# A change to a kernel

A Trainium2 kernel in Tile for eight cores. Each change is traced through the code before it is run; then its result is given, and at the end why.

## The inputs

From the reference program:

~~~python
D_MODEL = 1024
BATCH = 1
SEQ = 1024
DEPTH = 1
N_META = 16
ROPE_THETA = 10000.0
EPS = 1e-6
BLOCK_Q = 128
MLA_HEADS = 8
MLA_Q_RANK = 256
MLA_KV_RANK = 128
MLA_NOPE_DIM = 64
MLA_ROPE_DIM = 32
MLA_QK_DIM = MLA_NOPE_DIM + MLA_ROPE_DIM
MLA_V_DIM = 64
DSA_HEADS = 8
DSA_HEAD_DIM = 64
IDX_HEADS = 8
IDX_DIM = 64
TOPK_MAX = 256
MIX_WIDTH = MLA_HEADS * MLA_V_DIM + DSA_HEADS * DSA_HEAD_DIM
IN_SIZES = (MLA_Q_RANK, MLA_KV_RANK, MLA_ROPE_DIM,
            DSA_HEADS * DSA_HEAD_DIM, DSA_HEADS * DSA_HEAD_DIM, DSA_HEADS * DSA_HEAD_DIM,
            IDX_HEADS * IDX_DIM, IDX_DIM, IDX_HEADS)
C_IN = sum(IN_SIZES)
D_FF_RAW = -(-8 * D_MODEL // 3)
D_FF = -(-D_FF_RAW // 256) * 256
kernel_name = 'hybrid_mla_dsa_meta_layer'
_drawn_inputs = setup_float32
def setup_float32(seed: int = 0) -> dict:
    key = jax.random.key(0)
    ks = jax.random.split(key, 16)
    f32 = jnp.float32
    def w(k, shape, fan_in):
        return jax.random.normal(k, shape, f32) * (fan_in ** -0.5)
    def g(k, shape):
        return 1.0 + 0.02 * jax.random.normal(k, shape, f32)
    return {
        'x': jax.random.normal(ks[0], (BATCH, SEQ, D_MODEL), f32),
        'meta_tokens': jax.random.normal(ks[1], (N_META, D_MODEL), f32),
        'attn_norm_g': g(ks[2], (DEPTH, D_MODEL)),
        'w_in': w(ks[3], (DEPTH, D_MODEL, C_IN), D_MODEL),
        'mla_q_norm_g': g(ks[4], (DEPTH, MLA_Q_RANK)),
        'w_uq': w(ks[5], (DEPTH, MLA_Q_RANK, MLA_HEADS * MLA_QK_DIM), MLA_Q_RANK),
        'mla_kv_norm_g': g(ks[6], (DEPTH, MLA_KV_RANK)),
        'w_ukv': w(ks[7], (DEPTH, MLA_KV_RANK, MLA_HEADS * (MLA_NOPE_DIM + MLA_V_DIM)), MLA_KV_RANK),
        'w_o': w(ks[8], (DEPTH, MIX_WIDTH, D_MODEL), MIX_WIDTH),
        'ffn_norm_g': g(ks[9], (DEPTH, D_MODEL)),
        'w_gate': w(ks[10], (DEPTH, D_MODEL, D_FF), D_MODEL),
        'w_up': w(ks[11], (DEPTH, D_MODEL, D_FF), D_MODEL),
        'w_down': w(ks[12], (DEPTH, D_FF, D_MODEL), D_FF),
        'final_norm_g': g(ks[13], (D_MODEL,)),
    }
def setup_float32(seed=0):
    import zlib
    import numpy as np
    out = dict(_drawn_inputs(seed))
    spreads = {}
    factors = {'attn_norm_g': 5.028,
     'mla_q_norm_g': 8.0,
     'mla_kv_norm_g': 8.0,
     'ffn_norm_g': 3.887,
     'final_norm_g': 2.744}
    for name, (base, spread) in spreads.items():
        noise = np.random.default_rng([zlib.crc32(name.encode()), seed]).standard_normal(out[name].shape)
        drawn = base * np.exp(spread * noise) if base else spread * noise
        out[name] = __import__('jax').numpy.asarray(drawn.astype(out[name].dtype))
    for name, factor in factors.items():
        out[name] = (out[name] * factor).astype(out[name].dtype)
    return out
def setup_inputs():
    return {k: jnp.asarray(v).astype(jnp.bfloat16) for k, v in setup_float32(0).items()}
~~~

## The kernel

This version passes the check below.

~~~python
import ml_dtypes
import numpy as np
import concourse.bass as bass
from concourse import mybir
F32 = mybir.dt.float32
BF16 = mybir.dt.bfloat16
F16 = mybir.dt.float16
I32 = mybir.dt.int32
ALU = mybir.AluOpType
AF = mybir.ActivationFunctionType
AX = mybir.AxisListType
NEG = -1.0e30
EPS = 1e-6
NCORE = 8
NROUND = 7
def input_shard_spec():
    return {}
def _tables():
    def cs(pos, half):
        inv = np.power(np.float32(10000.0), -np.arange(half, dtype=np.float32) / np.float32(half)).astype(np.float32)
        ang = (pos.astype(np.float32)[:, None] * inv[None, :]).astype(np.float32).astype(np.float64)
        return np.cos(ang), np.sin(ang)
    def rows(pos):
        c, s = cs(pos, 32)
        c16, s16 = cs(pos, 16)
        return np.concatenate([c, c, -s, s, c16, c16, -s16, s16], axis=1)
    main = np.zeros((NCORE, 128, 320), np.float32)
    for c in range(NCORE):
        main[c, :, :192] = rows(16 + 8 * np.arange(128) + c)
        main[c, :, 192] = c
        main[c, :, 240:248] = np.arange(1, 9)
        sz = [2.0 / 3.0 ** (n + 1) for n in range(NROUND)]
        main[c, :, 256:258] = (1 + sz[0], -(1 + 2 * sz[0]))
        for n in range(NROUND):
            main[c, :, 258 + 2 * n:260 + 2 * n] = (sz[n], -sz[n])
            d = (0.0, sz[n]) if n == NROUND - 1 else (sz[n + 1] - sz[n], 2 * (sz[n] - sz[n + 1]))
            main[c, :, 288 + 2 * n:290 + 2 * n] = d
    meta = np.zeros((128, 256), np.float32)
    for q in range(4):
        meta[32 * q:32 * q + 16, :192] = rows(np.arange(16))
    return main, meta
def kernel(tc, ins, outs):
    nc = tc.nc
    V, S, G, T, SY = nc.vector, nc.scalar, nc.gpsimd, nc.tensor, nc.sync
    x = ins["x"]
    w_in = ins["w_in"][0].rearrange("(k p) c -> p k c", p=128)
    tabs = _tables()
    t_main = nc.inline_tensor(tabs[0], name="tmain")
    t_meta = nc.inline_tensor(tabs[1], name="tmeta")
    t_eyeb = nc.inline_tensor(np.eye(128).astype(ml_dtypes.bfloat16), name="teyeb")
    t_eyeh = nc.inline_tensor(np.eye(128).astype(np.float16), name="teyeh")
    pid = SY.partition_id()
    with (
        tc.sbuf_pool(name="cst", bufs=1) as cst,
        tc.sbuf_pool(name="wt", bufs=1) as wt,
        tc.sbuf_pool(name="wk", bufs=1) as wk,
        tc.sbuf_pool(name="wk2", bufs=2) as wk2,
        tc.sbuf_pool(name="pf4", bufs=3) as pf4,
        tc.sbuf_pool(name="pf2", bufs=6) as pf2,
        tc.sbuf_pool(name="pb2", bufs=4) as pb2,
        tc.sbuf_pool(name="pw", bufs=11) as pw,
        tc.psum_pool(name="psb", bufs=2) as psb,
        tc.psum_pool(name="pss", bufs=2) as pss,
    ):
        def f4(shape, dt=F32):
            return pf4.tile(shape, dt, name="f4", tag="f4")
        def f2(shape, dt=F32):
            return pf2.tile(shape, dt, name="f2", tag="f2")
        def b2(shape, dt=F16):
            return pb2.tile(shape, dt, name="b2", tag="b2")
        def W(shape):
            return pw.tile(shape, BF16, name="W", tag="W")
        def big(dt=F32, n=1024):
            return psb.tile([128, n], dt, name="big", tag="big")
        def sm(dt=F32, n=512):
            return pss.tile([128, n], dt, name="sm", tag="sm")
        def ac(dt=F32, n=512):
            return pss.tile([128, n], dt, name="ac", tag="ac")
        SYNC = mybir.DependencyInfo(mybir.DependencyClass.Sync, mybir.DependencyReason.DATA)
        def gate(dma, after):
            tc.add_manual_dep(dma.ins, after.ins.name, SYNC, reason="queue order")
        xb = cst.tile([128, 1024], BF16, name="xb")
        xmb = f2([16, 1024], BF16)
        tm = cst.tile([128, 320], F32, name="tm")
        tmm = cst.tile([128, 256], F32, name="tmm")
        eyeb = cst.tile([128, 128], BF16, name="eyeb")
        eyeh = cst.tile([128, 128], F16, name="eyeh")
        g8 = cst.tile([8, 128], BF16, name="g8")
        w_ki = wt.tile([128, 8, 72], BF16, name="w_ki")
        w_qi = W([128, 8, 512])
        gkv = cst.tile([128, 128], BF16, name="gkv")
        gq = cst.tile([128, 256], BF16, name="gq")
        w_kvr = wt.tile([128, 8, 160], BF16, name="w_kvr")
        w_cqq = W([128, 3584])
        w_cq = w_cqq[:, 0:2048].rearrange("p (k c) -> p k c", k=8)
        w_uq = w_cqq[:, 2048:3584].rearrange("p (k c) -> p k c", k=2)
        w_ukv = wt.tile([128, 1024], BF16, name="w_ukv")
        SY.dma_start(out=xb[:], in_=x.rearrange("o (i c) d -> (o c) i d", c=8)[bass.ds(pid, 1), :, :].rearrange("o i d -> (o i) d"))
        SY.dma_start(out=w_ki[:], in_=w_in[:, :, 2464:2536])
        S.dma_start(out=eyeb[:], in_=t_eyeb[:, :])
        S.dma_start(out=g8[:], in_=ins["attn_norm_g"][0].rearrange("(k p) -> k p", p=128))
        S.dma_start(out=xmb[:], in_=ins["meta_tokens"][:, :])
        warm = cst.tile([128, 1], F32, name="warm")
        mhalf = cst.tile([128, 1], F32, name="mhalf")
        V.memset(mhalf[:], -0.5)
        S.activation(out=warm[:], in_=mhalf[:], func=AF.Square)
        SY.dma_start(out=tm[:], in_=t_main[bass.ds(pid, 1), :, :].rearrange("o i d -> (o i) d"))
        S.dma_start(out=eyeh[:], in_=t_eyeh[:, :])
        S.dma_start(out=tmm[:], in_=t_meta[:, :])
        SY.dma_start(out=w_qi[:], in_=w_in[:, :, 1952:2464])
        SY.dma_start(out=w_kvr[:], in_=w_in[:, :, 256:416])
        S.dma_start(out=gkv[:], in_=ins["mla_kv_norm_g"][0:1, :].to_broadcast([128, 128]))
        S.dma_start(out=gq[:], in_=ins["mla_q_norm_g"][0:1, :].to_broadcast([128, 256]))
        SY.dma_start(out=w_cq, in_=w_in[:, :, 0:256])
        w_ks, w_vs, w_qs = W([128, 8, 512]), W([128, 8, 512]), W([128, 8, 512])
        gf = cst.tile([128, 1024], BF16, name="gf")
        gfin = cst.tile([128, 1024], BF16, name="gfin")
        junk = wk.tile([128, 1040], BF16, name="junk")
        junk2 = wk.tile([128, 1040], BF16, name="junk2")
        def rstd(dst, ss, n, np_=128):
            V.tensor_scalar(out=dst, in0=ss, scalar1=1.0 / n, scalar2=EPS, op0=ALU.mult, op1=ALU.add)
            G.tensor_tensor(out=dst, in0=dst, in1=mhalf[0:np_, :], op=ALU.pow)
        st = cst.tile([128, 64], F32, name="st")
        stm = cst.tile([16, 16], F32, name="stm")
        uh = wk.tile([128, 8, 144], BF16, name="uh")
        ul = wk.tile([128, 8, 144], BF16, name="ul")
        uf = wk.tile([128, 8, 160], F16, name="uf")
        onesf = cst.tile([128, 128], F32, name="onesf")
        diag = cst.tile([128, 128], F32, name="diag")
        gT = cst.tile([128, 8], F32, name="gT")
        KIV = pw.tile([128, 2, 8, 256], F16, name="KIV", tag="W")
        KI, KV = KIV[:, 0], KIV[:, 1]
        KR = cst.tile([128, 8, 128], F16, name="KR")
        KS = pw.tile([128, 8, 512], F16, name="KS", tag="W")
        VS = W([128, 8, 512])
        w_o = [W([128, 4, 1024]) for _ in range(2)]
        kiM = cst.tile([128, 2, 16], F16, name="kiM")
        kvM = cst.tile([128, 256], F16, name="kvM")
        krM = cst.tile([128, 128], F16, name="krM")
        ksM = cst.tile([128, 4, 16], F16, name="ksM")
        vsM = cst.tile([128, 512], BF16, name="vsM")
        kiL = wk.tile([128, 256], F16, name="kiL")
        kvL = wk.tile([128, 256], F16, name="kvL")
        krL = wk.tile([128, 128], F16, name="krL")
        ksL = wk.tile([128, 512], F16, name="ksL")
        vsL = wk.tile([128, 512], BF16, name="vsL")
        qiT = wk.tile([128, 8, 128], F16, name="qiT", tag="qi2")
        cqT = wk.tile([128, 2, 128], F16, name="cqT")
        qT = wk.tile([128, 4, 8, 32], F16, name="qT")
        qaT = wk.tile([128, 4, 8, 32], F16, name="qaT")
        qsT = wk.tile([128, 4, 4, 2, 32], F16, name="qsT")
        wukT = wk.tile([64, 8, 128], BF16, name="wukT", tag="wk2")
        score = wk.tile([128, 1040], F32, name="score")
        mask = cst.tile([128, 1024], BF16, name="mask")
        sel = cst.tile([128, 4, 4, 32], BF16, name="sel")
        groups = [list(range(8))]
        cc_cm = tc.collective(replica_groups=groups, shared_outs=[KIV[:], KR[:], KS[:], VS[:]], sems=5)
        cc = cc_cm.__enter__()
        ET = mybir.EngineType
        ms = tc.manual_schedule(engines={ET.PE})
        ms.__enter__()
        def send(slot, dst, src, pat="R p f -> S p R f", **kw):
            cc.remote_dma_broadcast_einops(dst, src, remote_sem=cc.sems[slot], repeat=pat, **kw)
            trig = cc.last_trigger
            cc.wait_inc(cc.sems[slot], 16, acquire=[dst])
            return trig
        SHUF = "R (b j) f -> S (R j) b f"
        G.memset(onesf[:], 1.0)
        dio = f4([128, 8, 8, 16], I32)
        G.iota(dio[:], pattern=[[128, 8], [1, 8], [8, 16]], base=0, channel_multiplier=-8)
        G.tensor_copy(sel[:], eyeb[:].rearrange("p (g q) -> p g q", g=4).unsqueeze(2).to_broadcast([128, 4, 4, 32]))
        pg = ac(BF16, 1024)
        T.transpose(pg[:, 0:8], g8[:], eyeb[0:8, 0:8])
        V.tensor_copy(gT[:], pg[:, 0:8])
        tt = f4([128, 8, 128])
        pt = sm(BF16, 1024)
        for k in range(8):
            T.transpose(pt[:, k * 128:(k + 1) * 128], xb[:, k * 128:(k + 1) * 128], eyeb[:])
        ptv = pt[:].rearrange("p (k c) -> p k c", k=8)
        S.activation(out=junk[:, 0:1024], in_=xb[:], func=AF.Square, accum_out=st[:, 0:1])
        for hf in range(2):
            c = slice(hf * 4, hf * 4 + 4)
            V.tensor_tensor(out=tt[:, c], in0=ptv[:, c], in1=gT[:, c].unsqueeze(2).to_broadcast([128, 4, 128]), op=ALU.mult)
            S.copy(out=uh[:, c, 0:128], in_=tt[:, c])
        rstd(st[:, 1:2], st[:, 0:1], 1024)
        for hf in range(2):
            c = slice(hf * 4, hf * 4 + 4)
            V.tensor_tensor(out=ul[:, c, 0:128], in0=tt[:, c], in1=uh[:, c, 0:128], op=ALU.subtract)
        def scaled(src, r, n, lo):
            V.tensor_scalar(out=diag[0:n, 0:n], in0=eyeh[0:n, 0:n], scalar1=r, scalar2=None, op0=ALU.mult)
            pr = ac()
            T.matmul(pr[:, 0:n], lhsT=onesf[0:n, :], rhs=diag[0:n, 0:n], start=True, stop=True)
            V.tensor_tensor(out=uf[:, :, lo:lo + n], in0=src, in1=pr[:, 0:n].unsqueeze(1).to_broadcast([128, 8, n]), op=ALU.mult)
        def proj(ps, w, lo, hi, both=False, meta=False, ks=range(8)):
            m = slice(128, 144) if meta else slice(0, 128)
            us = [uh, ul] if both else [uf]
            for k in ks:
                for j, u in enumerate(us):
                    T.matmul(ps, lhsT=u[:, k, m], rhs=w[:, k, lo:hi], start=(k == 0 and j == 0), stop=(k == 7 and j == len(us) - 1))
        def rope(out, src, nh, d, r, np_=128, tab=None, off=0, eng=None, add=None):
            tab = tm if tab is None else tab
            eng = eng or V
            h = d // 2
            o = off
            cos = tab[0:np_, o:o + d].unsqueeze(1).to_broadcast([np_, nh, d])
            ns = tab[0:np_, o + d:o + d + h].unsqueeze(1).to_broadcast([np_, nh, h])
            ps_ = tab[0:np_, o + d + h:o + 2 * d].unsqueeze(1).to_broadcast([np_, nh, h])
            A = f2([128, 512])
            B = f2([128, 512])
            Av = A[0:np_, 0:nh * d].rearrange("p (n d) -> p n d", n=nh)
            Bv = B[0:np_, 0:nh * d].rearrange("p (n d) -> p n d", n=nh)
            def mul(o_, i_, t_):
                if r is None:
                    eng.tensor_tensor(out=o_, in0=i_, in1=t_, op=ALU.mult)
                else:
                    eng.scalar_tensor_tensor(out=o_, in0=i_, scalar=r, in1=t_, op0=ALU.mult, op1=ALU.mult)
            mul(Av, src, cos)
            mul(Bv[:, :, 0:h], src[:, :, h:d], ns)
            mul(Bv[:, :, h:d], src[:, :, 0:h], ps_)
            (add or eng).tensor_tensor(out=out, in0=Av, in1=Bv, op=ALU.add)
        G.tensor_scalar(out=mask[:], in0=dio[:].rearrange("p a b c -> p (a b c)"), scalar1=tm[:, 192:193], scalar2=NEG, op0=ALU.is_gt, op1=ALU.mult)
        def split_hl(r, np_, eng):
            d = wk2.tile([128, 4, 64], F16, name="kid")
            rb = r[0:np_, :].unsqueeze(1).to_broadcast([np_, 2, 64])
            eng.tensor_copy(d[0:np_, 0:2, :], rb)
            eng.tensor_tensor(out=d[0:np_, 2:4, :], in0=rb, in1=d[0:np_, 0:2, :], op=ALU.subtract)
            return d
        def ki_T(d, np_, dst):
            p2 = sm(F16, 1024)
            dv = d[0:np_].rearrange("p a b -> p (a b)")
            for j in range(2):
                T.transpose(p2[:, j * np_:(j + 1) * np_], dv[:, j * 128:(j + 1) * 128], eyeh[0:np_, 0:np_])
            S.copy(out=dst, in_=p2[:, 0:2 * np_])
        def kv_a(ps, np_, meta, tab, so=2):
            ss = (stm if meta else st)
            S.activation(out=junk[0:np_, 0:128], in_=ps[0:np_, 0:128], func=AF.Square, accum_out=ss[0:np_, so:so + 1])
            kr = wk2.tile([128, 32], F32, name="krs")
            S.copy(out=kr[0:np_, :], in_=ps[0:np_, 128:160])
            r = wk2.tile([128, 32], F16, name="krr")
            rstd(ss[0:np_, so + 1:so + 2], ss[0:np_, so:so + 1], 128, np_)
            rope(r[0:np_, :].unsqueeze(1), kr[0:np_, :].unsqueeze(1), 1, 32, None, np_, tab, 128, eng=G)
            return r
        def kv_b(ps, np_, meta, dr, so=2):
            ss = (stm if meta else st)
            V.scalar_tensor_tensor(out=dr[0:np_, :], in0=ps[0:np_, 0:128], scalar=ss[0:np_, so + 1:so + 2], in1=gkv[0:np_, :], op0=ALU.mult, op1=ALU.mult)
        def kv_T(r, np_, dt, dr):
            p2 = sm(F16, 1024)
            T.transpose(p2[:, 0:np_], dr[0:np_, :], eyeh[0:np_, 0:np_])
            T.transpose(p2[64:96, 128:128 + np_], r[0:np_, :], eyeh[0:np_, 0:np_])
            S.copy(out=dt[:, 0:np_], in_=p2[:, 0:np_])
            S.copy(out=dt[64:96, 128:128 + np_], in_=p2[64:96, 128:128 + np_])
        def qi_rows(pq):
            qr = f2([128, 4, 64])
            rope(qr[:], pq[:, 0:256].rearrange("p (n d) -> p n d", n=4), 4, 64, st[:, 1:2])
            qd = b2([128, 4, 128])
            S.copy(out=qd[:, :, 0:64], in_=qr[:])
            return qr, qd
        def qi_lo(qr, qd):
            V.tensor_tensor(out=qd[:, :, 64:128], in0=qr[:], in1=qd[:, :, 0:64], op=ALU.subtract)
        def qi_T(qd, hf):
            p2 = ac(F16, 1024)
            for h in range(4):
                T.transpose(p2[:, h * 128:(h + 1) * 128], qd[:, h, :], eyeh[:])
            S.copy(out=qiT[:, hf * 4:hf * 4 + 4, :].rearrange("p a b -> p (a b)"), in_=p2[:, 0:512])
        pmt = ac(BF16, 1024)
        for k in range(8):
            T.transpose(pmt[:, k * 16:(k + 1) * 16], xmb[:, k * 128:(k + 1) * 128], eyeb[0:16, 0:16])
        pki = sm()
        proj(pki[:, 0:72], w_ki, 0, 72, both=True)
        kir = wk2.tile([128, 64], F32, name="kir")
        rope(kir[:].unsqueeze(1), pki[:, 0:64].unsqueeze(1), 1, 64, st[:, 1:2])
        kd = split_hl(kir, 128, V)
        V.tensor_scalar(out=st[:, 8:16], in0=pki[:, 64:72], scalar1=(8 ** -0.5) * 0.125, scalar2=st[:, 1:2], op0=ALU.mult, op1=ALU.mult)
        junkm = f2([16, 1024], BF16)
        S.activation(out=junkm[:], in_=xmb[:], func=AF.Square, accum_out=stm[:, 0:1])
        rstd(stm[:, 1:2], stm[:, 0:1], 1024, 16)
        tmt = f2([128, 8, 16])
        V.tensor_tensor(out=tmt[:], in0=pmt[:, 0:128].rearrange("p (k c) -> p k c", k=8), in1=gT[:].unsqueeze(2).to_broadcast([128, 8, 16]), op=ALU.mult)
        V.tensor_copy(uh[:, :, 128:144], tmt[:])
        V.tensor_tensor(out=ul[:, :, 128:144], in0=tmt[:], in1=uh[:, :, 128:144], op=ALU.subtract)
        pq0 = ac()
        proj(pq0[:, 0:256], w_qi, 0, 256, both=True, ks=range(4))
        ki_T(kd, 128, kiL[:])
        s_ki = send(0, KI, kiL[:])
        gate(SY.dma_start(out=w_ukv[:], in_=ins["w_ukv"][0]), s_ki)
        gate(SY.dma_start(out=w_uq, in_=ins["w_uq"][0].rearrange("(k p) c -> p k c", p=128)), s_ki)
        gate(SY.dma_start(out=w_ks[:], in_=w_in[:, :, 928:1440]), s_ki)
        gate(SY.dma_start(out=w_vs[:], in_=w_in[:, :, 1440:1952]), s_ki)
        G.memset(kvL[:], 0.0)
        G.memset(uf[:, :, 144:160], 0.0)
        G.memset(kvM[:], 0.0)
        G.memset(krM[:], 0.0)
        proj(pq0[:, 0:256], w_qi, 0, 256, both=True, ks=range(4, 8))
        qr0, qd0 = qi_rows(pq0)
        qi_lo(qr0, qd0)
        pq1 = sm()
        proj(pq1[:, 0:256], w_qi, 256, 512, both=True, ks=range(4))
        scaled(tt[:], st[:, 1:2], 128, 0)
        proj(pq1[:, 0:256], w_qi, 256, 512, both=True, ks=range(4, 8))
        qi_T(qd0, 0)
        scaled(tmt[:], stm[:, 1:2], 16, 128)
        qr1, qd1 = qi_rows(pq1)
        qi_lo(qr1, qd1)
        G.memset(qT[96:128], 0.0)
        def KB(t, c0):
            return t[:, :, c0:c0 + 128].rearrange("p r (b j) -> p b r j", j=16)
        KIv = [KB(KI, 0), KB(KI, 128)]
        def idx_mm(h):
            pb = big()
            for half in range(2):
                for t in range(2):
                    T.matmul(pb[:, half * 512:(half + 1) * 512], lhsT=qiT[:, h, :], rhs=KIv[t][:, half * 4:half * 4 + 4], start=(t == 0), stop=(t == 1))
            return pb
        def idx_acc(h, pb):
            rl = f4([128, 1024])
            S.activation(out=rl[:], in_=pb[:], func=AF.Relu)
            if h == 0:
                V.tensor_scalar(out=score[:, 0:1024], in0=rl[:], scalar1=st[:, 8:9], scalar2=None, op0=ALU.mult)
            else:
                V.scalar_tensor_tensor(out=score[:, 0:1024], in0=rl[:], scalar=st[:, 8 + h:9 + h], in1=score[:, 0:1024], op0=ALU.mult, op1=ALU.add)
        X = {}
        groups_ff = [(0, 4), (4, 4), (8, 4), (12, 4), (16, 4), (20, 2)]
        wg_d = ins["w_gate"][0].rearrange("(k p) c -> p k c", p=128)
        wu_d = ins["w_up"][0].rearrange("(k p) c -> p k c", p=128)
        wd_d = ins["w_down"][0].rearrange("(k p) c -> p k c", p=128)
        ffw = []
        def ff_load(n, after=None):
            for _ in range(n):
                b0, nb = groups_ff[len(ffw) // 3]
                which = len(ffw) % 3
                if which < 2:
                    t = W([128, 8, 512])
                    d = SY.dma_start(out=t[:, :, 0:nb * 128], in_=(wg_d, wu_d)[which][:, :, b0 * 128:(b0 + nb) * 128])
                else:
                    t = W([128, 4, 1024])
                    d = SY.dma_start(out=t[:, 0:nb, :], in_=wd_d[:, b0:b0 + nb, :])
                if after is not None:
                    gate(d, after)
                ffw.append(t)
        def c0():
            X["pc"] = ac()
            proj(X["pc"][:, 0:256], w_cq, 0, 256)
        def p0():
            S.activation(out=junk[:, 0:256], in_=X["pc"][:, 0:256], func=AF.Square, accum_out=st[:, 4:5])
            rstd(st[:, 5:6], st[:, 4:5], 256)
        def c1():
            X["pkv"] = sm()
            proj(X["pkv"][:, 0:160], w_kvr, 0, 160)
        def p1():
            X["krr"] = kv_a(X["pkv"], 128, False, tm)
            X["cqn"] = wk.tile([128, 256], F16, name="cqn")
            V.scalar_tensor_tensor(out=X["cqn"][:], in0=X["pc"][:, 0:256], scalar=st[:, 5:6], in1=gq[:], op0=ALU.mult, op1=ALU.mult)
        def c2():
            qi_T(qd1, 1)
            X["pki"] = ac()
            proj(X["pki"][0:16, 0:72], w_ki, 0, 72, both=True, meta=True)
        def p2():
            kb(X["pkv"], 128, False, krL)
            X["kis"] = wk2.tile([128, 64], F32, name="kir")
            S.mul(out=X["kis"][0:16, :], in_=X["pki"][0:16, 0:64], mul=stm[:, 1:2])
            kr = wk2.tile([128, 64], F32, name="kirr")
            rope(kr[0:16, :].unsqueeze(1), X["kis"][0:16, :].unsqueeze(1), 1, 64, None, 16, tmm, eng=G)
            X["kdm"] = split_hl(kr, 16, G)
        kb = kv_b
        def c3():
            X["pcq"] = sm(F16, 1024)
            for k in range(2):
                T.transpose(X["pcq"][:, k * 128:(k + 1) * 128], X["cqn"][:, k * 128:(k + 1) * 128], eyeh[:])
        def p3():
            S.copy(out=cqT[:].rearrange("p a b -> p (a b)"), in_=X["pcq"][:, 0:256])
        def c4():
            kv_T(X["krr"], 128, kvL, krL)
            send(1, KV, kvL[:])
            s_kr = send(2, KR[:], krL[:], SHUF, sizes={"b": 8})
            gate(SY.dma_start(out=w_qs[:], in_=w_in[:, :, 416:928]), s_kr)
            for i in range(2):
                gate(SY.dma_start(out=w_o[i][:], in_=ins["w_o"][0].rearrange("(k p) c -> p k c", p=128)[:, 4 * i:4 * i + 4, :]), s_kr)
            gate(SY.dma_start(out=gf[:], in_=ins["ffn_norm_g"][0:1, :].to_broadcast([128, 1024])), s_kr)
            gate(SY.dma_start(out=gfin[:], in_=ins["final_norm_g"].rearrange("(o d) -> o d", o=1).to_broadcast([128, 1024])), s_kr)
            ff_load(2, s_kr)
            X["puk"] = ac(BF16, 1024)
            for h in range(8):
                T.transpose(X["puk"][:, h * 128:(h + 1) * 128], w_ukv[:, h * 128:(h + 1) * 128], eyeb[:])
        def p4():
            S.copy(out=wukT[:].rearrange("p a b -> p (a b)"), in_=X["puk"][0:64, :])
        def c5():
            X["pu"] = []
            for mk, h0, h1 in ((sm, 0, 5), (ac, 5, 8)):
                ps = mk()
                X["pu"].append(ps)
                for k in range(2):
                    T.matmul(ps[:, 0:96 * (h1 - h0)], lhsT=cqT[:, k, :], rhs=w_uq[:, k, 96 * h0:96 * h1], start=(k == 0), stop=(k == 1))
        def p5():
            X["qm"] = wk.tile([128, 8, 96], F16, name="qm")
            for ps, h0, h1 in ((X["pu"][0], 0, 5), (X["pu"][1], 5, 8)):
                v = ps[:, 0:96 * (h1 - h0)].rearrange("p (n d) -> p n d", n=h1 - h0)
                rope(X["qm"][:, h0:h1, 64:96], v[:, :, 64:96], h1 - h0, 32, None, 128, tm, 128)
                S.copy(out=X["qm"][:, h0:h1, 0:64], in_=v[:, :, 0:64])
            ff_load(1)
        def c6():
            ki_T(X["kdm"], 16, kiM[:].rearrange("p a b -> p (a b)"))
            X["pkm"] = sm()
            proj(X["pkm"][0:16, 0:160], w_kvr, 0, 160, meta=True)
        def p6():
            X["krm"] = kv_a(X["pkm"], 16, True, tmm)
        def c7():
            pm = ac()
            for h in range(8):
                for t in range(2):
                    T.matmul(pm[:, h * 16:(h + 1) * 16], lhsT=qiT[:, h, :], rhs=kiM[:, t, :], start=(t == 0), stop=(t == 1))
            rm = wk.tile([128, 8, 16], F32, name="rm")
            S.activation(out=rm[:].rearrange("p a b -> p (a b)"), in_=pm[:, 0:128], func=AF.Relu)
            V.tensor_tensor(out=rm[:], in0=rm[:], in1=st[:, 8:16].unsqueeze(2).to_broadcast([128, 8, 16]), op=ALU.mult)
            V.tensor_reduce(out=score[:, 1024:1040], in_=rm[:].rearrange("p a b -> p b a"), axis=AX.X, op=ALU.add)
            pq = ac(F16, 1024)
            for h in range(8):
                T.transpose(pq[0:96, h * 128:(h + 1) * 128], X["qm"][:, h, :], eyeh[:])
            S.mul(out=qT[0:96], in_=pq[0:96, :].rearrange("p (h g q) -> p g h q", h=8, g=4), mul=96 ** -0.5)
        cpe = [c0, c1, c2, c3, c4, c5, c6, c7]
        cpo = [p0, p1, p2, p3, p4, p5, p6]
        for h in range(8):
            pb = idx_mm(h)
            if h:
                cpo[h - 1]()
            idx_acc(h, pb)
            cpe[h]()
        Pb = []
        for par in range(2):
            row = []
            for g in range(4):
                n = 256 * (g + 1)
                t = wk.tile([128, n + 128], BF16, name=f"P{par}{g}")
                G.memset(t[:, n + 16:n + 128], 0.0)
                row.append(t)
            Pb.append(row)
        G.memset(qsT[:], 0.0)
        G.memset(vsM[:], 0.0)
        sm_t = cst.tile([128, 128], F32, name="smt")
        oT = wk.tile([128, 8, 128], BF16, name="oT", tag="qi2")
        oc = wk.tile([128, 8, 128], BF16, name="oc", tag="wk2")
        dmask = cst.tile([128, 1040], BF16, name="dmask")
        KVa, KVr = KB(KV, 0), KB(KV, 128)
        KSv = [KB(KS, 128 * a) for a in range(4)]
        def chunks(g):
            return [(0, 2 * g + 2)] if g < 2 else [(0, 4), (4, 2 * g + 2)]
        def mla_q(hg, g):
            return (t[:, g, 4 * hg:4 * hg + 4, :].rearrange("p h q -> p (h q)") for t in (qaT, qT))
        def mla_s(ps, hg, g):
            qa, qr_ = mla_q(hg, g)
            for b0, b1 in chunks(g):
                o = ps[:, 128 * b0:128 * b1]
                T.matmul(o, lhsT=qa, rhs=KVa[:, b0:b1], start=True, stop=False)
                T.matmul(o, lhsT=qr_, rhs=KVr[:, b0:b1], start=False, stop=True)
            c = slice(256 * g, 256 * g + 256)
            T.matmul(ps[:, c], lhsT=sel[:, g].rearrange("p h q -> p (h q)"), rhs=mask[:, c], start=False, stop=True, skip_group_check=True)
        def mla_m(o, hg, g):
            qa, qr_ = mla_q(hg, g)
            T.matmul(o, lhsT=qa, rhs=kvM[:, 0:16], start=True, stop=False)
            T.matmul(o, lhsT=qr_, rhs=kvM[:, 128:144], start=False, stop=True)
        def mla_pv(t):
            p, pT, nb = ac(), t["pT"], t["nb"]
            for i in range(nb):
                T.matmul(p[:, 0:128], lhsT=pT[:, i, :], rhs=KR[:, i, :] if i < nb - 1 else krM[:], start=(i == 0), stop=(i == nb - 1))
            t["od"] = wk2.tile([128, 128], BF16, name="od")
            S.mul(out=t["od"][:], in_=p[:, 0:128], mul=t["su"])
        def mla_o(t):
            hg, g = t["hg"], t["g"]
            p2 = sm(BF16, 1024)
            T.transpose(p2[:, 0:128], t["od"][:], eyeb[:])
            S.copy(out=oc[:, 4 * hg:4 * hg + 4, 32 * g:32 * g + 32], in_=p2[:, 0:128].rearrange("p (h q) -> p h q", h=4))
        def dsa_s(ps, hg, g):
            for b0, b1 in chunks(g):
                for a in range(2):
                    o = ps[64 * a:64 * a + 64, 128 * b0:128 * b1]
                    T.matmul(o, lhsT=qsT[:, g, 2 * hg + a].rearrange("p b q -> p (b q)"), rhs=KSv[2 * hg + a][:, b0:b1], start=True, stop=False)
                    T.matmul(o, lhsT=sel[:, g, 0:2].rearrange("p h q -> p (h q)"), rhs=dmask[:, 128 * b0:128 * b1], start=False, stop=True)
        def dsa_m(o, hg, g):
            for a in range(2):
                T.matmul(o[64 * a:64 * a + 64], lhsT=qsT[:, g, 2 * hg + a].rearrange("p b q -> p (b q)"), rhs=ksM[:, 2 * hg + a, :], start=True, stop=False)
                T.matmul(o[64 * a:64 * a + 64], lhsT=sel[:, g, 0:2].rearrange("p h q -> p (h q)"), rhs=dmask[:, 1024:1040], start=False, stop=True)
        def dsa_pv(t):
            p, pT, nb, hg = ac(), t["pT"], t["nb"], t["hg"]
            for i in range(nb):
                for h in range(4):
                    hh = 4 * hg + h
                    rhs = VS[:, i, hh * 64:hh * 64 + 64] if i < nb - 1 else vsM[:, hh * 64:hh * 64 + 64]
                    T.matmul(p[32 * h:32 * h + 32, 0:64], lhsT=pT[:, i, 32 * h:32 * h + 32], rhs=rhs, start=(i == 0), stop=(i == nb - 1), tile_position=(0, 32 * h))
            t["od"] = wk2.tile([128, 128], BF16, name="od")
            S.mul(out=t["od"][:].rearrange("p (a b) -> p a b", a=2), in_=p[:, 0:64].unsqueeze(1).to_broadcast([128, 2, 64]), mul=t["su"])
        def dsa_o(t):
            hg, g = t["hg"], t["g"]
            p2 = sm(BF16, 1024)
            T.transpose(p2[:, 0:128], t["od"][:], eyeb[:])
            for b in range(2):
                iv = p2[64 * b:64 * b + 64, 0:128].rearrange("p (a b q) -> p a b q", a=2, b=2)[:, :, b, :]
                S.copy(out=oT[64 * b:64 * b + 64, 4 + 2 * hg:6 + 2 * hg, 32 * g:32 * g + 32], in_=iv)
        tiles = []
        for kind in range(2):
            for g in (3, 2, 1, 0):
                for hg in range(2):
                    n_ = len(tiles)
                    tiles.append(dict(kind=kind, hg=hg, g=g, n=256 * (g + 1), nb=2 * g + 3, P=Pb[hg][g],
                                      nm=sm_t[:, 4 * n_:4 * n_ + 1], nm2=sm_t[:, 4 * n_ + 1:4 * n_ + 2],
                                      su=sm_t[:, 4 * n_ + 2:4 * n_ + 3], su2=sm_t[:, 4 * n_ + 3:4 * n_ + 4]))
        def meta3(kind):
            p9 = ac()
            m9 = wk2.tile([128, 2, 16], F32, name="m9")
            for hg in range(2):
                (dsa_m if kind else mla_m)(p9[:, 16 * hg:16 * hg + 16], hg, 3)
            S.copy(out=m9[:].rearrange("p a b -> p (a b)"), in_=p9[:, 0:32])
            n2 = wk2.tile([128, 2], F32, name="n9")
            V.tensor_reduce(out=n2[:], in_=m9[:], axis=AX.X, op=ALU.max, negate=True)
            for hg in range(2):
                tiles[8 * kind + hg]["m9"] = m9[:, hg, :]
                tiles[8 * kind + hg]["n9"] = n2[:, hg:hg + 1]
        def s_S(t):
            t["ps"] = big()
            (dsa_s if t["kind"] else mla_s)(t["ps"], t["hg"], t["g"])
            if t["g"] < 3:
                (dsa_m if t["kind"] else mla_m)(t["ps"][:, t["n"]:t["n"] + 16], t["hg"], t["g"])
        def s_max(t):
            n = t["n"]
            if t["g"] < 3:
                V.tensor_reduce(out=t["nm"], in_=t["ps"][:, 0:n + 16], axis=AX.X, op=ALU.max, negate=True)
            else:
                V.tensor_reduce(out=t["nm"], in_=t["ps"][:], axis=AX.X, op=ALU.max, negate=True)
                V.tensor_tensor(out=t["nm"], in0=t["nm"], in1=t["n9"], op=ALU.min)
        def s_exp(t):
            n, P = t["n"], t["P"]
            if t["g"] < 3:
                S.activation(out=P[:, 0:n + 16], in_=t["ps"][:, 0:n + 16], func=AF.Exp, bias=t["nm"], accum_out=t["su"])
            else:
                S.activation(out=P[:, 0:n], in_=t["ps"][:], func=AF.Exp, bias=t["nm"], accum_out=t["su"])
                S.activation(out=P[:, n:n + 16], in_=t["m9"], func=AF.Exp, bias=t["nm"], accum_out=t["su2"])
        def s_sum(t):
            if t["g"] == 3:
                V.tensor_tensor(out=t["su"], in0=t["su"], in1=t["su2"], op=ALU.add)
            V.reciprocal(t["su"], t["su"])
        def s_T(t):
            nb = t["nb"]
            split = [nb] if nb <= 5 else [(nb + 1) // 2, nb // 2]
            t["pT"] = wk2.tile([128, 9, 128], BF16, name="pT")
            i0 = 0
            for k, ns in enumerate(split):
                pp = sm(BF16, 1024)
                for i in range(ns):
                    b = i0 + i
                    T.transpose(pp[:, i * 128:(i + 1) * 128], t["P"][:, b * 128:b * 128 + 128], eyeb[:])
                (S.copy if k == len(split) - 1 and nb != 5 else V.tensor_copy)(out=t["pT"][:, i0:i0 + ns, :].rearrange("p a b -> p (a b)"), in_=pp[:, 0:ns * 128])
                i0 += ns
        def s_PV(t):
            (dsa_pv if t["kind"] else mla_pv)(t)
        def s_O(t):
            (dsa_o if t["kind"] else mla_o)(t)
        A = st[:, 16:17]
        stp = cst.tile([128, 64], F32, name="stp")
        cur = cst.tile([128, 2 * NROUND + 2], F32, name="cur")
        nxt = cst.tile([128, 2 * NROUND], F32, name="nxt")
        tv = cst.tile([128, 8], F32, name="tv")
        cn = cst.tile([128, 2 * NROUND], F32, name="cn")
        def topk_begin():
            V.tensor_reduce(out=A, in_=score[:], axis=AX.X, op=ALU.max, apply_absolute_value=True)
            V.tensor_scalar(out=A, in0=A, scalar1=1.0001, scalar2=1e-20, op0=ALU.mult, op1=ALU.add)
            V.tensor_scalar(out=st[:, 17:18], in0=A, scalar1=2.0, scalar2=None, op0=ALU.mult)
            V.tensor_scalar(out=score[:, 1024:1040], in0=score[:, 1024:1040], scalar1=st[:, 17:18], scalar2=None, op0=ALU.add)
            V.tensor_scalar(out=cur[:, 0:2], in0=tm[:, 256:258], scalar1=A, scalar2=None, op0=ALU.mult)
            V.scalar_tensor_tensor(out=score[:, 0:1024], in0=score[:, 0:1024], scalar=st[:, 17:18], in1=mask[:], op0=ALU.add, op1=ALU.add)
        def topk_count(n):
            V.tensor_scalar(out=junk[:], in0=score[:], scalar1=cur[:, 2 * n:2 * n + 1], scalar2=None, op0=ALU.is_ge, op1=ALU.add, accum_out=cn[:, 2 * n:2 * n + 1])
            S.activation(out=junk2[:], in_=score[:], func=AF.Sign, bias=cur[:, 2 * n + 1:2 * n + 2], accum_out=cn[:, 2 * n + 1:2 * n + 2])
            if n == 0:
                V.tensor_scalar(out=stp[:], in0=tm[:, 256:320], scalar1=A, scalar2=None, op0=ALU.mult)
            V.tensor_tensor(out=nxt[:, 2 * n:2 * n + 2], in0=cur[:, 2 * n:2 * n + 2], in1=stp[:, 32 + 2 * n:34 + 2 * n], op=ALU.add)
        def topk_step(n):
            c1, c2 = cn[:, 2 * n:2 * n + 1], cn[:, 2 * n + 1:2 * n + 2]
            V.tensor_scalar(out=c1, in0=c1, scalar1=255.5, scalar2=None, op0=ALU.is_ge)
            V.tensor_scalar(out=c2, in0=c2, scalar1=511.0 - 1040.0, scalar2=c1, op0=ALU.is_ge, op1=ALU.add)
            V.scalar_tensor_tensor(out=cur[:, 2 * n + 2:2 * n + 4], in0=stp[:, 2 + 2 * n:4 + 2 * n], scalar=c2, in1=nxt[:, 2 * n:2 * n + 2], op0=ALU.mult, op1=ALU.add)
        top, ntop = cur[:, 2 * NROUND:2 * NROUND + 1], cur[:, 2 * NROUND + 1:2 * NROUND + 2]
        def topk_finish():
            S.activation(out=junk2[:], in_=score[:], func=AF.Sign, bias=ntop, accum_out=tv[:, 4:5])
            cand = pf4.tile([128, 1040], F32, name="f4", tag="f4")
            V.scalar_tensor_tensor(out=cand[:], in0=score[:], scalar=top, in1=score[:], op0=ALU.is_lt, op1=ALU.mult)
            v8 = cst.tile([128, 8], F32, name="v8")
            V.max(out=v8[:], in_=cand[:])
            V.tensor_scalar(out=tv[:, 5:6], in0=tv[:, 4:5], scalar1=-0.5, scalar2=256.0 - 520.0, op0=ALU.mult, op1=ALU.add)
            V.tensor_scalar(out=tv[:, 5:6], in0=tv[:, 5:6], scalar1=8.0, scalar2=0.5, op0=ALU.min, op1=ALU.add)
            o8 = cst.tile([128, 8], F32, name="o8")
            V.tensor_scalar(out=o8[:], in0=tm[:, 240:248], scalar1=tv[:, 5:6], scalar2=None, op0=ALU.is_le)
            V.scalar_tensor_tensor(out=o8[:, 0:7], in0=o8[:, 1:8], scalar=-1.0, in1=o8[:, 0:7], op0=ALU.mult, op1=ALU.add)
            V.scalar_tensor_tensor(out=o8[:], in0=o8[:], scalar=1.0, in1=v8[:], op0=ALU.mult, op1=ALU.mult, accum_out=tv[:, 6:7])
            V.tensor_scalar(out=tv[:, 6:7], in0=tv[:, 6:7], scalar1=-1.0e29, scalar2=None, op0=ALU.max)
            V.tensor_scalar(out=dmask[:], in0=score[:], scalar1=tv[:, 6:7], scalar2=NEG, op0=ALU.is_lt, op1=ALU.mult)
        def meta_cols(w):
            ps = sm()
            for k in range(8):
                for q in range(4):
                    T.matmul(ps[32 * q:32 * q + 32, 0:128], lhsT=uf[:, k, 128:160], rhs=w[:, k, 128 * q:128 * q + 128], start=(k == 0), stop=(k == 7), tile_position=(0, 32 * q))
            return ps
        def e0():
            X["pks"] = ac()
            proj(X["pks"][:], w_ks, 0, 512)
        def q0():
            X["ksr"] = f2([128, 512])
            S.copy(out=X["ksr"][:], in_=X["pks"][:])
            X["ksq"] = b2([128, 8, 64])
            rope(X["ksq"][:], X["ksr"][:].rearrange("p (n d) -> p n d", n=8), 8, 64, None, eng=G)
        def e1():
            X["pvs"] = ac()
            proj(X["pvs"][:], w_vs, 0, 512)
        def q1():
            S.copy(out=vsL[:], in_=X["pvs"][:])
        def e2():
            X["pqs"] = ac()
            proj(X["pqs"][:], w_qs, 0, 512)
        def q2():
            X["qsr"] = f2([128, 512])
            S.copy(out=X["qsr"][:], in_=X["pqs"][:])
        def e3():
            X["pk2"] = ac(F16, 1024)
            rv = X["ksq"][:].rearrange("p (a b) d -> p a (b d)", a=4)
            for a in range(4):
                T.transpose(X["pk2"][:, a * 128:(a + 1) * 128], rv[:, a, :], eyeh[:])
            X["pmk"] = meta_cols(w_ks)
        def q3():
            S.copy(out=ksL[:], in_=X["pk2"][:, 0:512])
            send(3, KS[:], ksL[:])
            s_vs = send(4, VS[:], vsL[:], SHUF, sizes={"b": 8})
            X["qsq"] = b2([128, 8, 64])
            rope(X["qsq"][:], X["qsr"][:].rearrange("p (n d) -> p n d", n=8), 8, 64, None, eng=G)
            X["ksmr"] = f2([128, 128])
            X["ksmq"] = wk2.tile([128, 2, 64], F16, name="ksmq")
            S.copy(out=X["ksmr"][:], in_=X["pmk"][:, 0:128])
            rope(X["ksmq"][:], X["ksmr"][:].rearrange("p (n d) -> p n d", n=2), 2, 64, None, 128, tmm, eng=G)
        def e4():
            X["pmv"] = meta_cols(w_vs)
        def q4():
            for q in range(4):
                S.copy(out=vsM[0:16, 128 * q:128 * q + 128], in_=X["pmv"][32 * q:32 * q + 16, 0:128])
        def e6():
            X["pqT"] = ac(F16, 1024)
            qv = X["qsq"][:].rearrange("p (a b) d -> p a (b d)", a=4)
            for a in range(4):
                T.transpose(X["pqT"][:, a * 128:(a + 1) * 128], qv[:, a, :], eyeh[:])
            X["pkT"] = sm(F16, 1024)
            T.transpose(X["pkT"][:, 0:128], X["ksmq"][:].rearrange("p a b -> p (a b)"), eyeh[:])
        def q6():
            pv = X["pqT"][:, 0:512].rearrange("p (a g q) -> p g a q", a=4, g=4)
            S.mul(out=qsT[0:64, :, :, 0, :], in_=pv[0:64], mul=0.125)
            S.mul(out=qsT[64:128, :, :, 1, :], in_=pv[64:128], mul=0.125)
            S.copy(out=ksM[:], in_=X["pkT"][:, 0:128].rearrange("p (a x) -> p a x", x=32)[:, :, 0:16])
        none = lambda: None
        epe = [e0, e1, e2, e3, e4, none, e6, none]
        epo = [q0, q1, q2, q3, q4, none, q6, none]
        kv_b(X["pkm"], 16, True, krM)
        topk_begin()
        pa = big()
        for h in range(8):
            T.matmul(pa[:, h * 128:(h + 1) * 128], lhsT=wukT[:, h, :], rhs=qT[0:64, :, h, :], start=True, stop=True)
        S.copy(out=qaT[:], in_=pa[:].rearrange("p (h g q) -> p g h q", h=8, g=4))
        kv_T(X["krm"], 16, kvM, krM)
        s_S(tiles[0])
        meta3(0)
        topk_count(0)
        s_S(tiles[1])
        s_max(tiles[0])
        s_exp(tiles[0])
        topk_step(0)
        s_max(tiles[1])
        for i in range(8):
            t = tiles[i]
            if i < 6:
                topk_count(i + 1)
            elif i == 6:
                topk_finish()
            if i == 0:
                s_exp(tiles[1])
            s_T(t)
            s_sum(t)
            if i + 2 < 8:
                s_S(tiles[i + 2])
            if i < 6:
                topk_step(i + 1)
            if i:
                s_O(tiles[i - 1])
            s_PV(t)
            if i + 2 < 8:
                s_max(tiles[i + 2])
                s_exp(tiles[i + 2])
            if i:
                epo[i - 1]()
            epe[i]()
        s_O(tiles[7])
        po = ac()
        for a in range(4):
            for b in range(2):
                h = 2 * a + b
                T.matmul(po[64 * b:64 * b + 64, a * 128:(a + 1) * 128], lhsT=w_ukv[:, h * 128 + 64:h * 128 + 128], rhs=oc[:, h, :], start=True, stop=True)
        S.copy(out=oT[:, 0:4, :].rearrange("p a b -> p (a b)"), in_=po[:])
        h1 = f4([128, 1024])
        hg = b2([128, 1024], BF16)
        hgT = b2([128, 8, 128], BF16)
        def out_proj(k0):
            ph = big()
            for half in range(2):
                c = slice(half * 512, half * 512 + 512)
                for k in range(k0, k0 + 4):
                    T.matmul(ph[:, c], lhsT=oT[:, k, :], rhs=w_o[k // 4][:, k % 4, c], start=(k == k0), stop=(k == k0 + 3))
                V.tensor_tensor(out=h1[:, c], in0=ph[:, c], in1=(xb if k0 == 0 else h1)[:, c], op=ALU.add)
                if k0:
                    V.tensor_tensor(out=hg[:, c], in0=h1[:, c], in1=gf[:, c], op=ALU.mult)
                    S.activation(out=junk[:, c], in_=h1[:, c], func=AF.Square, accum_out=st[:, 20 + half:21 + half])
        meta3(1)
        for t in tiles[8:10]:
            s_S(t)
            s_max(t)
            s_exp(t)
        for i in range(8, 16):
            t = tiles[i]
            s_T(t)
            s_sum(t)
            if i > 8:
                s_O(tiles[i - 1])
            if i + 2 < 16:
                s_S(tiles[i + 2])
            s_PV(t)
            if i + 2 < 16:
                s_max(tiles[i + 2])
                s_exp(tiles[i + 2])
            if i == 13:
                out_proj(0)
        s_O(tiles[15])
        cc_cm.__exit__(None, None, None)
        def rows_T(half):
            p2 = sm(BF16, 1024)
            for k in range(4):
                T.transpose(p2[:, k * 128:(k + 1) * 128], hg[:, half * 512 + k * 128:half * 512 + (k + 1) * 128], eyeb[:])
            S.copy(out=hgT[:, 4 * half:4 * half + 4, :].rearrange("p a b -> p (a b)"), in_=p2[:, 0:512])
        def rms(dst, s0):
            V.tensor_tensor(out=st[:, s0:s0 + 1], in0=st[:, s0:s0 + 1], in1=st[:, s0 + 1:s0 + 2], op=ALU.add)
            rstd(dst, st[:, s0:s0 + 1], 1024)
        S.activation(out=warm[:], in_=tiles[15]["su"], func=AF.Silu)
        out_proj(4)
        rows_T(0)
        rows_T(1)
        rms(st[:, 22:23], 20)
        V.tensor_scalar(out=diag[:], in0=eyeh[:], scalar1=st[:, 22:23], scalar2=None, op0=ALU.mult)
        Rb = f2([128, 128])
        mT = cst.tile([128, 22, 128], BF16, name="mT")
        ph2 = big()
        pgu = {}
        def ff_gu(i):
            b0, nb = groups_ff[i]
            if len(ffw) < 3 * i + 3:
                ff_load(3 * i + 3 - len(ffw))
            pgu[i] = (sm(), ac())
            for b in range(nb):
                for ps_, w in zip(pgu[i], ffw[3 * i:3 * i + 2]):
                    for k in range(8):
                        T.matmul(ps_[:, b * 128:(b + 1) * 128], lhsT=w[:, k, b * 128:(b + 1) * 128], rhs=hgT[:, k, :], start=(k == 0), stop=(k == 7))
        def ff_act(i):
            b0, nb = groups_ff[i]
            pg, pu = pgu.pop(i)
            n = nb * 128
            v = lambda t: t[:, 0:n].rearrange("p (b q) -> p b q", b=nb)
            rb = Rb[:].unsqueeze(1).to_broadcast([128, nb, 128])
            sg = f2([128, 512])
            su = f2([128, 512])
            V.tensor_tensor(out=v(sg), in0=v(pg), in1=rb, op=ALU.mult)
            V.tensor_tensor(out=v(su), in0=v(pu), in1=rb, op=ALU.mult)
            S.activation(out=sg[:, 0:n], in_=sg[:, 0:n], func=AF.Silu)
            V.tensor_tensor(out=mT[:, b0:b0 + nb, :].rearrange("p a b -> p (a b)"), in0=su[:, 0:n], in1=sg[:, 0:n], op=ALU.mult)
        def ff_down(i, halves=range(2)):
            b0, nb = groups_ff[i]
            for half in halves:
                c = slice(half * 512, half * 512 + 512)
                for b in range(nb):
                    T.matmul(ph2[:, c], lhsT=mT[:, b0 + b, :], rhs=ffw[3 * i + 2][:, b, c], start=(b0 + b == 0), stop=(b0 + b == 21))
        ff_gu(0)
        pr = ac()
        T.matmul(pr[:, 0:128], lhsT=onesf[:], rhs=diag[:], start=True, stop=True)
        S.copy(out=Rb[:], in_=pr[:, 0:128])
        ff_act(0)
        for i in range(1, 6):
            ff_gu(i)
            ff_act(i)
            if i < 5:
                ff_down(i - 1)
        yo = b2([128, 1024], BF16)
        y = f4([128, 1024])
        for half in range(2):
            c = slice(half * 512, half * 512 + 512)
            ff_down(4, [half])
            ff_down(5, [half])
            V.tensor_tensor(out=h1[:, c], in0=ph2[:, c], in1=h1[:, c], op=ALU.add)
            S.activation(out=junk[:, c], in_=h1[:, c], func=AF.Square, accum_out=st[:, 24 + half:25 + half])
            V.tensor_tensor(out=y[:, c], in0=h1[:, c], in1=gfin[:, c], op=ALU.mult)
        rms(st[:, 26:27], 24)
        S.mul(out=yo[:, 0:512], in_=y[:, 0:512], mul=st[:, 26:27])
        V.tensor_scalar(out=yo[:, 512:1024], in0=y[:, 512:1024], scalar1=st[:, 26:27], scalar2=None, op0=ALU.mult)
        every = [W([128, 8, 512]) for _ in range(2)]
        ms.__exit__(None, None, None)
        with tc.collective(replica_groups=groups, shared_outs=[e[:] for e in every], sems=2) as c2:
            for i, e in enumerate(every):
                c2.remote_dma_broadcast_einops(e[:], yo[:, i * 512:i * 512 + 512], remote_sem=c2.sems[i], repeat="R p f -> S p R f")
            for i, e in enumerate(every):
                c2.wait_inc(c2.sems[i], 16, acquire=[e[:]])
                SY.dma_start(out=outs[0][0].rearrange("(i r) d -> i r d", r=8)[:, :, i * 512:i * 512 + 512], in_=e[:])
~~~

## The check

Each version is built for the chip and then run in the instruction-level simulator with its race detector on. The run must end, and the outputs must be finite and agree with the reference within bounds. A version can fail by a data race, a semaphore race, a deadlock, NaN or inf, wrong values, a read of memory that it has not written, or a refusal by the build. The simulator fills memory that was never written with NaN and refuses most reads of bytes that still belong to an earlier tile. Tile gives a tile its slot at its first write; tiles of one tag take their slots in the order in which the code first writes them, while other ready work may be reordered; a deadlock over slots is found when the kernel is built.

## Change 1, to the kernel above

~~~diff
--- before.py
+++ after.py
@@ -2,6 +2,7 @@
 import numpy as np
 import concourse.bass as bass
 from concourse import mybir
+from concourse.libnrt import PhysicalAddress, get_dma_mask_from_physical, logical_to_physical_core_id
 F32 = mybir.dt.float32
 BF16 = mybir.dt.bfloat16
 F16 = mybir.dt.float16
@@ -700,16 +701,16 @@
         h1 = f4([128, 1024])
         hg = b2([128, 1024], BF16)
         hgT = b2([128, 8, 128], BF16)
-        def out_proj(k0):
-            ph = big()
-            for half in range(2):
+        def out_proj(halves, ks):
+            for half, ph in halves:
                 c = slice(half * 512, half * 512 + 512)
-                for k in range(k0, k0 + 4):
-                    T.matmul(ph[:, c], lhsT=oT[:, k, :], rhs=w_o[k // 4][:, k % 4, c], start=(k == k0), stop=(k == k0 + 3))
-                V.tensor_tensor(out=h1[:, c], in0=ph[:, c], in1=(xb if k0 == 0 else h1)[:, c], op=ALU.add)
-                if k0:
-                    V.tensor_tensor(out=hg[:, c], in0=h1[:, c], in1=gf[:, c], op=ALU.mult)
-                    S.activation(out=junk[:, c], in_=h1[:, c], func=AF.Square, accum_out=st[:, 20 + half:21 + half])
+                for k in ks:
+                    T.matmul(ph[:, 0:512], lhsT=oT[:, k, :], rhs=w_o[k // 4][:, k % 4, c], start=(k == 0), stop=(k == 7))
+        def out_add(half, ph):
+            c = slice(half * 512, half * 512 + 512)
+            V.tensor_tensor(out=h1[:, c], in0=ph[:, 0:512], in1=xb[:, c], op=ALU.add)
+            V.tensor_tensor(out=hg[:, c], in0=h1[:, c], in1=gf[:, c], op=ALU.mult)
+            S.activation(out=junk[:, c], in_=h1[:, c], func=AF.Square, accum_out=st[:, 20 + half:21 + half])
         meta3(1)
         for t in tiles[8:10]:
             s_S(t)
@@ -727,8 +728,12 @@
             if i + 2 < 16:
                 s_max(tiles[i + 2])
                 s_exp(tiles[i + 2])
-            if i == 13:
-                out_proj(0)
+            if i == 14:
+                po_h = [(0, big())]
+                out_proj(po_h, range(4))
+        po_h.append((1, big()))
+        out_proj(po_h[1:], range(4))
+        out_proj(po_h, [4, 5])
         s_O(tiles[15])
         cc_cm.__exit__(None, None, None)
         def rows_T(half):
@@ -739,15 +744,17 @@
         def rms(dst, s0):
             V.tensor_tensor(out=st[:, s0:s0 + 1], in0=st[:, s0:s0 + 1], in1=st[:, s0 + 1:s0 + 2], op=ALU.add)
             rstd(dst, st[:, s0:s0 + 1], 1024)
-        S.activation(out=warm[:], in_=tiles[15]["su"], func=AF.Silu)
-        out_proj(4)
+        for hh in po_h:
+            out_proj([hh], [6, 7])
+            out_add(*hh)
+        S.activation(out=warm[:], in_=oT[:, 7, 0:1], func=AF.Silu)
         rows_T(0)
         rows_T(1)
         rms(st[:, 22:23], 20)
         V.tensor_scalar(out=diag[:], in0=eyeh[:], scalar1=st[:, 22:23], scalar2=None, op0=ALU.mult)
         Rb = f2([128, 128])
         mT = cst.tile([128, 22, 128], BF16, name="mT")
-        ph2 = big()
+        ph2 = [big(), big()]
         pgu = {}
         def ff_gu(i):
             b0, nb = groups_ff[i]
@@ -775,7 +782,7 @@
             for half in halves:
                 c = slice(half * 512, half * 512 + 512)
                 for b in range(nb):
-                    T.matmul(ph2[:, c], lhsT=mT[:, b0 + b, :], rhs=ffw[3 * i + 2][:, b, c], start=(b0 + b == 0), stop=(b0 + b == 21))
+                    T.matmul(ph2[half][:, 0:512], lhsT=mT[:, b0 + b, :], rhs=ffw[3 * i + 2][:, b, c], start=(b0 + b == 0), stop=(b0 + b == 21))
         ff_gu(0)
         pr = ac()
         T.matmul(pr[:, 0:128], lhsT=onesf[:], rhs=diag[:], start=True, stop=True)
@@ -792,7 +799,7 @@
             c = slice(half * 512, half * 512 + 512)
             ff_down(4, [half])
             ff_down(5, [half])
-            V.tensor_tensor(out=h1[:, c], in0=ph2[:, c], in1=h1[:, c], op=ALU.add)
+            V.tensor_tensor(out=h1[:, c], in0=ph2[half][:, 0:512], in1=h1[:, c], op=ALU.add)
             S.activation(out=junk[:, c], in_=h1[:, c], func=AF.Square, accum_out=st[:, 24 + half:25 + half])
             V.tensor_tensor(out=y[:, c], in0=h1[:, c], in1=gfin[:, c], op=ALU.mult)
         rms(st[:, 26:27], 24)
@@ -801,8 +808,16 @@
         every = [W([128, 8, 512]) for _ in range(2)]
         ms.__exit__(None, None, None)
         with tc.collective(replica_groups=groups, shared_outs=[e[:] for e in every], sems=2) as c2:
+            for arm in tc.SwitchCoreId([ET.Pool], n=128):
+                rank = arm.logical % NCORE
+                chip = [logical_to_physical_core_id(arm.logical - rank + r) for r in range(NCORE)]
+                to = PhysicalAddress.from_phys(chip[0], node_id=0)
+                for i, e in enumerate(every):
+                    c2.remote_dma(e[:, rank, :], yo[:, i * 512:i * 512 + 512], remote_sem=c2.sems[i], pid=to.pnc, routing_id=to.rid,
+                                  dma_engine_mask=get_dma_mask_from_physical(chip[rank], chip[0]))
+                if rank == 0:
+                    total = sum(get_dma_mask_from_physical(c, chip[0]).bit_count() for c in chip)
+                    for i, e in enumerate(every):
+                        c2.wait_inc(c2.sems[i], total, acquire=[e[:]])
             for i, e in enumerate(every):
-                c2.remote_dma_broadcast_einops(e[:], yo[:, i * 512:i * 512 + 512], remote_sem=c2.sems[i], repeat="R p f -> S p R f")
-            for i, e in enumerate(every):
-                c2.wait_inc(c2.sems[i], 16, acquire=[e[:]])
                 SY.dma_start(out=outs[0][0].rearrange("(i r) d -> i r d", r=8)[:, :, i * 512:i * 512 + 512], in_=e[:])
~~~

### Trace

1. Hunks in order.
 - New imports: `PhysicalAddress`, `get_dma_mask_from_physical`, `logical_to_physical_core_id`.
 - `out_proj` now takes `(half, ph)` pairs and `ks`; `out_add` takes the epilogue. Touched: `psb` tag `big`, `h1`, `hg`, `junk`, `st[:, 20:22]`.
 - Calls move: half 0, k 0..3 at `i == 14`; half 1, k 0..3 and then k 4, 5 after the loop; k 6, 7 after `s_O(tiles[15])`.
 - The Silu warm-up reads `oT[:, 7, 0:1]`.
 - `ph2` becomes two `big()` tiles, each used over columns 0:512.
 - The last collective: a broadcast to all cores becomes `remote_dma` towards `chip[0]` inside `SwitchCoreId([ET.Pool], n=128)`. `wait_inc` sits under `if rank == 0`. The output DMA stays outside the switch.

2. PSUM space and slots. `big` is 128 x 1024 fp32, 4 KiB or two banks per partition, twice, so four banks. `sm` and `ac` are one bank each, twice each, so four more. The total is the eight banks of 16 KiB, unchanged.
 Can a new `big` wait on a tile that is released only later? `s_S(tiles[14])` is issued at i=12 and `s_S(tiles[15])` at i=13. At i=14 `po_h[0]` takes the slot of tile 14, whose last reader is `s_exp(tiles[14])`, issued at i=12. `po_h[1]`, after the loop, takes the slot of tile 15, read last at i=13. Neither release depends on a later PE instruction. No cycle.

3. The split accumulation. For half 0, `start=(k == 0)` comes at i=14, then k=1..3; k=4, 5 follow after the loop, and k=6, 7 after `s_O(tiles[15])` with `stop=(k == 7)`. Between these stand transposes of tile 15, its PV matmuls and half 1's first group.
 Could another start flag clear half 0's written-bits? The Trainium skill (PSUM) limits what a first matmul clears to its own 2 KiB bank and the quadrants written. Half 0 lies in the first bank of one `big` slot and half 1 in the first bank of the other; `sm` and `ac` are in other banks. The partial sums survive.

4. Are the `oT` rows written before their matmuls? k=0..3 come from the `po` copy ahead of the DSA loop. k=4, 5 are `4 + 2 * hg:6 + 2 * hg` with hg=0, from tiles 8, 10, 12, 14. `s_O(tiles[i - 1])` runs for tile 14 at i=15, before `out_proj(po_h, [4, 5])`. k=6, 7 are hg=1, tiles 9, 11, 13, 15, and `s_O(tiles[15])` precedes them.
 The first trip is tile 8 (g=3, columns 96:128); the last is tile 15 (g=0, columns 0:32). The order holds.

5. Epilogue. `out_add(0, ph)` writes `h1[:, 0:512]` from `ph` and `xb`; `out_add(1, ph)` writes 512:1024. Only one VectorE input is in PSUM in each add. `hg` still names the b2 tile when the closure runs: the kernel-level loop over `hg` ends before `hg = b2(...)`, and the later loops over that name are inside functions.
 `oT[:, 7, 0:1]` is written on both 64-partition halves by tile 15, so the warm-up reads real data.

6. `ph2`. Both tiles are first written in `ff_down(0)`, half 0 then half 1; the `po_h` tiles they displace were last read by the two `out_add` calls, which do not depend on `ph2`. Each half starts at block 0 and stops at block 21. `ff_down(4, [half])` and `ff_down(5, [half])` finish each half before its add. Closed.

7. The new send. Rank r writes `every[:, r, :]` at `chip[0]`: for rank 0 slice 0, for rank 3 slice 3, for rank 7 slice 7. The shape is 128 x 512 on both sides. Rows `8*i + r` of the output match the load of `xb`, so core 0 receives the right layout.
 Is the count consistent? Each sender uses the mask for `(chip[rank], chip[0])` and `total` sums the same calls over `chip`. If each masked engine adds one, as the Trainium skill (DMA) describes completion counts per engine, the sum is exact; the bodies of the mask helper and `remote_dma` are not printed. Core 0 then acquires both tiles.

8. What happens on cores 1 to 7? The removed lines were the broadcast with `repeat="R p f -> S p R f"`, which filled `every` on every destination, and the unconditional `c2.wait_inc(c2.sems[i], 16, acquire=[e[:]])`. Now every arm addresses `to = PhysicalAddress.from_phys(chip[0], node_id=0)`. No printed send targets cores 1 to 7, and their arms contain no wait.

9. Do those cores still read `every`? The final loop is outside the switch: `SY.dma_start(out=outs[0]..., in_=e[:])`. The switch names only `ET.Pool`; SY runs the DMA on all eight cores. On core 3, say, `e` is a `W` slot taken from tag `W` with 11 buffers; its bytes were last filled by an earlier tile such as a weight block in `ffw`. Nothing on core 3 writes any of the 8 x 512 columns before SY reads all of them.
 Could the local share save one slice? No: core 3's own `yo` goes to `chip[0]` as well, so even slice 3 is unwritten locally. All 1 MiB of each tile is stale there.

10. Could a declaration count as the write? `shared_outs=[e[:] for e in every]` lists the tiles, but no printed line puts data in them. The check refuses most reads of bytes that still belong to an earlier tile. Whether listing alone transfers ownership in the simulator is not printed. If it does, cores 1 to 7 store stale weight data into their `outs`, which matters only if their outputs are compared. The selection of compared cores is also not printed.

11. Synchronisation elsewhere. On core 0 the SY DMA reads a tile acquired by the Pool wait in arm 0, which the builder can order. How the builder joins the arms is not printed. For cores 1 to 7 there is no increment of `c2.sems` and no wait on them, so no competing increments appear.

12. Weighing. The out-projection and `ph2` edits hold: slots, start flags and data order close. The riskiest access is the output DMA on cores 1 to 7. It reads tiles that the removed broadcast used to fill and that no printed line now fills. That happens on every schedule, ahead of any comparison of values. A pass remains possible if listing the tiles in `shared_outs` satisfies the read check and only core 0's output counts. The forecast is a read of memory still holding another tile's data.

Verdict before the run: it reads memory that it has not written, or goes out of bounds (chance of passing: 45 in 100).

### Result

The version read memory that it had not written, or went out of bounds.

~~~text
concourse.bass_interp.WorkerFailure: Worker process crashed during simulation: 3 (exit code 1), 4 (exit code 1), 5 (exit code 1), 6 (exit code 1), 7 (exit code 1), 8 (exit code 1)
Worker 3 raised RuntimeError: Attempt to read data for sbuf tensor W_2119 (id: 211) accessed memory that's potentially conflicting with
- W_1708 (line 73, id: 186)
(The other workers' errors are in this exception's `raised`, and on stderr.)
~~~

## Trying a fix

Step 9 found this: worker 3's read is SY's output DMA, outside the switch. W_2119 is likely one of `every`, and W_1708 (id 186, line 73) an earlier tag `W` tile there. A repair can confine that DMA to rank 0, the only rank filled; more sends would undo the change.

~~~diff
--- before.py
+++ after.py
@@ -809,5 +809,5 @@
         ms.__exit__(None, None, None)
         with tc.collective(replica_groups=groups, shared_outs=[e[:] for e in every], sems=2) as c2:
-            for arm in tc.SwitchCoreId([ET.Pool], n=128):
+            for arm in tc.SwitchCoreId([ET.Pool, ET.SP], n=128):
                 rank = arm.logical % NCORE
                 chip = [logical_to_physical_core_id(arm.logical - rank + r) for r in range(NCORE)]
@@ -820,4 +820,3 @@
                     for i, e in enumerate(every):
                         c2.wait_inc(c2.sems[i], total, acquire=[e[:]])
-            for i, e in enumerate(every):
-                SY.dma_start(out=outs[0][0].rearrange("(i r) d -> i r d", r=8)[:, :, i * 512:i * 512 + 512], in_=e[:])
+                        SY.dma_start(out=outs[0][0].rearrange("(i r) d -> i r d", r=8)[:, :, i * 512:i * 512 + 512], in_=e[:])
~~~

Only rank 0 now reads `every`, and each read inside its arm waits for that arm's count, so the reported access is gone. SP must take part in the switch because it issues the DMA. The risks are the name `ET.SP`, the mask total, and a comparison that also wants outputs from cores 1 to 7, which are no longer written. A gather addressed to one core suggests that core 0's output is enough, so a pass is more likely than not. Chance of passing: 72 in 100.

The patched version passed the check.

The run confirms the diagnosis: with the output DMA in the rank 0 arm, no core reads an unfilled `every`, and the gather to core 0 stays. The patch cures the fault; the patched version was not run on a chip. It gives up the outputs of cores 1 to 7, which are no longer written, and SP now takes the switch too. Its two hunks were tested only together.

## Why change 1 failed

The rule, in the statement of the check, is that most reads of bytes still belonging to an earlier tile are refused. Before the change the broadcast with `repeat="R p f -> S p R f"` filled `every` on each of the eight cores, so a read on any core was good. Listing `e[:]` in `shared_outs` did not count as a write, and a wait would not have helped: the join pads a count but brings no data.

On a chip (not run) the stale read only stores old bytes. The pass with those cores' outputs left unwritten implies that they are not compared, so likely only the checker objects.

The trace in hindsight. The forecast was right, decided by step 9 together with step 8.

Step 11 is false in "no increment of `c2.sems` and no wait on them": the join pads the other arms up to the largest announced count, and the DMA after it waits for that. Step 11 is also false in "the Pool wait in arm 0": `wait_inc` as called here runs nothing on Pool. It only declares the count, and the later reads of `every` wait for it.

Step 10's doubt about the declaration is settled: `shared_outs` alone does not satisfy the read check. Step 7 rested on unprinted helpers; the patched version keeps that sum, so it held in the simulator. Step 10's other doubt, which outputs are compared, is settled only by inference: the patched version passes although cores 1 to 7 store nothing.

To carry over. When a broadcast is narrowed to one destination core, follow every later read of its destination buffer on the cores that no longer receive, and either confine that read to the receiving core or check that something local writes the buffer first.
